# A change to a kernel

A Trainium2 kernel in Tile. Each change is traced through the code before it is run; then its result is given, and at the end why.

## The inputs

From the reference program:

~~~python
D_MODEL = 1024
BATCH = 1
SEQ = 512
DEPTH = 2
GRID_W = 64
CTX_LEN = 256
D_MIX = D_MODEL
F_GROUPS = 4
F_GROUP_DIM = 64
F_WIDTH = F_GROUPS * F_GROUP_DIM
MLA_HEADS = 8
QK_NOPE_DIM = 64
QK_ROPE_DIM = 32
V_HEAD_DIM = 64
MLA_WIDTH = MLA_HEADS * V_HEAD_DIM
Q_LORA_RANK = 256
KV_LORA_RANK = 128
CONV_WIDTH = D_MIX - F_WIDTH - MLA_WIDTH
CONV_KERNEL = 31
D_IN = F_WIDTH + Q_LORA_RANK + KV_LORA_RANK + QK_ROPE_DIM + 2 * CONV_WIDTH
SPLITS = (F_WIDTH,
          F_WIDTH + Q_LORA_RANK,
          F_WIDTH + Q_LORA_RANK + KV_LORA_RANK,
          F_WIDTH + Q_LORA_RANK + KV_LORA_RANK + QK_ROPE_DIM)
D_FF = 4 * D_MODEL
N_MOD = 6
ROPE_BASE = 10000.0
ROPE_AXIS_DIM = QK_ROPE_DIM // 2
ATTN_SCALE = (QK_NOPE_DIM + QK_ROPE_DIM) ** -0.5
Q_BLOCK = 128
EPS = 1e-6
kernel_name = "hybrid_fourier_mla_conformer_dit"
_drawn_inputs = setup_inputs
def setup_inputs(seed: int = 0) -> dict:
    key = jax.random.key(seed)
    ks = jax.random.split(key, 24)
    f32 = jnp.float32
    L = DEPTH
    def nrm(k, shape, scale):
        return jax.random.normal(k, shape, f32) * scale
    return {
        "x": nrm(ks[0], (BATCH, SEQ, D_MODEL), 1.0),
        "c": nrm(ks[1], (BATCH, D_MODEL), 1.0),
        "ctx": nrm(ks[2], (BATCH, CTX_LEN, D_MODEL), 1.0),
        "c_ctx": nrm(ks[3], (D_MODEL,), 1.0),
        "w_mod": nrm(ks[4], (L, D_MODEL, N_MOD * D_MODEL), 0.5 * D_MODEL ** -0.5),
        "b_mod": nrm(ks[5], (L, N_MOD * D_MODEL), 0.01),
        "norm1_g": 1.0 + nrm(ks[6], (L, D_MODEL), 0.05),
        "w_in": nrm(ks[7], (L, D_MODEL, D_IN), D_MODEL ** -0.5),
        "q_norm_g": 1.0 + nrm(ks[8], (L, Q_LORA_RANK), 0.05),
        "w_uq": nrm(ks[9], (L, Q_LORA_RANK, MLA_HEADS * (QK_NOPE_DIM + QK_ROPE_DIM)), Q_LORA_RANK ** -0.5),
        "kv_norm_g": 1.0 + nrm(ks[10], (L, KV_LORA_RANK), 0.05),
        "w_ukv": nrm(ks[11], (L, KV_LORA_RANK, MLA_HEADS * (QK_NOPE_DIM + V_HEAD_DIM)), KV_LORA_RANK ** -0.5),
        "w_fourier": nrm(ks[12], (L, F_WIDTH, F_WIDTH), F_WIDTH ** -0.5),
        "w_dw": nrm(ks[13], (L, CONV_KERNEL, CONV_WIDTH), CONV_KERNEL ** -0.5),
        "b_dw": nrm(ks[14], (L, CONV_WIDTH), 0.01),
        "conv_ln_g": 1.0 + nrm(ks[15], (L, CONV_WIDTH), 0.05),
        "conv_ln_b": nrm(ks[16], (L, CONV_WIDTH), 0.01),
        "w_pw2": nrm(ks[17], (L, CONV_WIDTH, CONV_WIDTH), CONV_WIDTH ** -0.5),
        "w_o": nrm(ks[18], (L, D_MIX, D_MODEL), D_MIX ** -0.5),
        "norm2_g": 1.0 + nrm(ks[19], (L, D_MODEL), 0.05),
        "w_mlp1": nrm(ks[20], (L, D_MODEL, D_FF), D_MODEL ** -0.5),
        "w_mlp2": nrm(ks[21], (L, D_FF, D_MODEL), D_FF ** -0.5),
        "final_norm_g": 1.0 + nrm(ks[22], (D_MODEL,), 0.05),
    }
def setup_inputs(seed=0):
    import zlib
    import numpy as np
    out = dict(_drawn_inputs(seed))
    spreads = {}
    factors = {'ctx': 5.358,
     'b_mod': 2.717,
     'norm1_g': 5.255,
     'q_norm_g': 8.0,
     'kv_norm_g': 8.0,
     'b_dw': 8.0,
     'conv_ln_g': 7.186,
     'conv_ln_b': 8.0}
    for name, (base, spread) in spreads.items():
        noise = np.random.default_rng([zlib.crc32(name.encode()), seed]).standard_normal(out[name].shape)
        drawn = base * np.exp(spread * noise) if base else spread * noise
        out[name] = __import__('jax').numpy.asarray(drawn.astype(out[name].dtype))
    for name, factor in factors.items():
        out[name] = (out[name] * factor).astype(out[name].dtype)
    return out
~~~

## The kernel

This version passes the check below. Parts that the changes do not touch are left out, as marked.

~~~python
import contextlib
import numpy as np
import concourse.bass as bass
import concourse.bacc as bacc
import concourse.tile as tile
from concourse import mybir
from concourse.bass_utils import run_bass_kernel_spmd
F32 = mybir.dt.float32
F32R = mybir.dt.float32r
BF16 = mybir.dt.bfloat16
AF = mybir.ActivationFunctionType
ALU = mybir.AluOpType
AX = mybir.AxisListType
PSUM = bass.MemoryType.PSUM
P = 128
D = 1024
KT = D // P
S = 512
C = 256
T = S + C
DEPTH = 2
H = 8
EPS = 1e-6
SCALE = 96.0 ** -0.5
DFF = 4096
TAPS = 31
# ... lines 27 to 39 stand in the diff
               ("lng", 2), ("lnb", 2), ("wdw", 2 * TAPS)):
    for _l in range(DEPTH):
        _V[_n, _l] = (_nv, _w)
        _nv += _w
_V["gf", 0] = (_nv, 8)
_nv += 8
NV = _nv
def body(tc, A, out):
    nc = tc.nc
    V, SC, PE, GP, SY = nc.vector, nc.scalar, nc.tensor, nc.gpsimd, nc.sync
    cnt = [0]
    def f(ap):
        return ap.bitcast(F32)
    def nm(s):
        cnt[0] += 1
        return f"{s}{cnt[0]}"
    def pool(name, **kw):
        cm = tc.tile_pool(name=nm(name), bufs=1, **kw)
        p = cm.__enter__()
        return p, lambda: cm.__exit__(None, None, None)
    cst, cst_close = pool("cst")
    wp, wp_close = pool("wp")
# ... lines 62 to 64 left out
    def ps():
        return psp.tile([P, 1024], F32, tag="ps", name=nm("ps"), bufs=2)
    def psb():
        return psp.tile([P, 1024], F32, tag="pv", name=nm("pv"), bufs=1)
    def pst():
        return psp.tile([P, 512], F32, tag="tr", name=nm("tr"), bufs=2)
    def psr():
        rot[0] += 1
        return psb() if rot[0] % 3 == 0 else ps()
    def tmp(n=T):
        return tp.tile([P, T], F32, tag="t", name=nm("t"), bufs=4)[:, :n]
# ... lines 76 to 92 left out
    wcfg = {"raw": [(wp, 2)], "hl": [(wp, 2)], "i": 0}
    def load_w(src, n, dst=None, tag="hl", bufs=2):
        i = wcfg["i"]
        wcfg["i"] += 1
        rp, rb = wcfg["raw"][i % len(wcfg["raw"])]
        raw = rp.tile([P, 1024], F32, tag="raw", name=nm("raw"), bufs=rb)[:, :n]
        SY.dma_start(raw, src)
        if dst is None:
            dst, bufs = wcfg["hl"][i % len(wcfg["hl"])]
        w = dst.tile([P, 2, n], F32R, tag=tag, name=nm(tag), bufs=bufs)
        SC.activation(w[:, 0], raw, AF.Copy)
        GP.tensor_tensor(w[:, 1], raw, f(w[:, 0]), ALU.subtract)
        return w
    def mm(o, l, r, start, stop):
        PE.matmul(o, lhsT=l, rhs=r, start=start, stop=stop)
    def mm3(outs, whi, wlo, first, last):
        for o, ah, al in outs:
            mm(o, whi, ah, first, False)
            mm(o, whi, al, False, False)
        for o, ah, al in outs:
            mm(o, wlo, ah, False, last)
    def rstd_cols(sqs, nt, n):
        pt = pst()
        for t in range(nt):
            for i, sq in enumerate(sqs):
                mm(pt[:, 2 * t:2 * t + 2], sq[:, t * P:(t + 1) * P], ones, i == 0, i == len(sqs) - 1)
        var = small(nt)
        V.tensor_scalar(var, pt[:, 0:2 * nt:2], 1.0 / n, EPS, ALU.mult, ALU.add)
        rs = small(nt)
        GP.tensor_tensor(rs, var, mhalf[:, :nt], ALU.pow)
        return rs
    def bcast(rs, nt, pt):
        for t in range(nt):
            mm(pt[:, t * P:(t + 1) * P], rs[:, t:t + 1].to_broadcast([P, P]), ident, True, True)
        return pt
    def add_square(acc, src, first):
        if first:
            SC.activation(acc, src, AF.Square)
        else:
            s = tmp(acc.shape[-1])
            SC.activation(s, src, AF.Square)
            V.tensor_tensor(acc, acc, s, ALU.add)
# ... lines 135 to 140 stand in the diff
            if next(g, 0) == 0:
                bg.remove(g)
    def norm_chain(xt, acc, seg, l, w, h):
        a, b, v = seg
        n = b - a
        rs = rstd_cols([q(a, b) for q in acc], n // P, D)
        yield 1
        bc = bcast(rs, n // P, pst())
        for k in range(KT):
            if k == KT // 2:
                yield 1
            t = tmp(n)
            V.scalar_tensor_tensor(t, xt(k, a, b), av[l][v][:, 8 * w + k:8 * w + k + 1], bc[:, :n],
                                   ALU.mult, ALU.mult)
            sh = mod[l][v][:, 24 * w + k:24 * w + k + 1]
            hi, lo = h(k, 0, a, b), h(k, 1, a, b)
            SC.activation(hi, t, AF.Identity, bias=sh)
# ... lines 158 to 164 stand in the diff
        yield 1
        bc = bcast(rs, n // P, pst())
        def scaled(k):
            t = tmp(n)
            V.scalar_tensor_tensor(t, xt(k, a, b), av[l][v][:, 8 + k:9 + k], bc[:, :n], ALU.mult, ALU.mult)
            return t, mod[l][v][:, 24 + k:25 + k]
        for k in range(KT) if half == 0 else ():
# ... lines 172 to 195 stand in the diff
        n = b - a
        rs = rstd_cols([q(a, b) for q in acc], n // P, D)
        yield 1
        bc = bcast(rs, n // P, pst())
        for k in range(KT):
            o = op.tile([P, n], F32, tag="o", name=nm("o"), bufs=8)
            V.scalar_tensor_tensor(o, xt(k, a, b), vc("gf", 0, k), bc[:, :n], ALU.mult, ALU.mult)
            SY.dma_start(out[:, k, a:b], o)
        yield 1
    def lin(ws, h, parts, m=P, hook=None):
        pts = [psr() for _ in ws]
        o0 = parts[0][0]
        for k in range(KT):
            for w, pt in zip(ws, pts):
                mm3([(pt[:m, a - o0:b - o0], h(k, 0, a, b), h(k, 1, a, b)) for a, b, _ in parts],
                    w[:, 0, k * m:(k + 1) * m], w[:, 1, k * m:(k + 1) * m], k == 0, k == KT - 1)
            if hook is not None:
                hook(k)
        return pts
    def silu_(t, n):
        s = tmp(n)
        SC.activation(s, t, AF.Sigmoid)
        V.tensor_tensor(t, t, s, ALU.mult)
    def open_mods(nw, later=False, side="left"):
        p, close = pool("bc", side=side)
        c = p.tile([P, 2, D], F32, name=nm("cb"))
        SY.dma_start(c, A["crow"].to_broadcast([P, 2, D]))
        def go():
            for v in range(2):
                for h in range(2):
                    silu_(c[:, v, h * 512:h * 512 + 512], 512)
        if later:
            late.append(go)
        else:
            go()
        return p, c, close, nw, p, [None]
    def mod_group(o, l, g, nv=2):
        p, c, _, nw, mp = o[:5]
        w = (mp.tile([P, D], F32, tag="mw", name=nm("mw"), bufs=nw) if nw else
             wp.tile([P, D], F32, tag="raw", name=nm("raw"), bufs=2))
# ... lines 236 to 248 left out
    def start(h):
        x0, x0_close = pool("x0")
        ws, ws_close = pool("ws")
        xt = x0.tile([P, KT, T], F32, name="x0")
        acc = x0.tile([P, T], F32, name="sq0")
        silu_(cpp.rearrange("p a b -> p (a b)"), 2 * KT)
        pt = psb()
        gens = [norm_chain(lambda k, a, b: xt[:, k, a:b], [lambda a, b: acc[:, a:b]], s, 0, 0, h) for s in ((0, S, 0), (S, T, 1))]
        for n in range(4):
            pr = ps()
            for kh in range(2):
                w = ws.tile([P, 2048], F32, tag="wm", name=nm("wm"), bufs=3)
                SY.dma_start(w, A["wmod0"][n, kh])
                if n < 3:
                    for k in range(KT)[(2 * n + kh) * 3 // 2:(2 * n + kh + 1) * 3 // 2]:
                        SY.dma_start(xt[:, k, 0:S], A["x"][:, k, 0:S])
                        add_square(acc[:, 0:S], xt[:, k, 0:S], k == 0)
                if n == 0 and kh == 1:
                    SY.dma_start(vec, A["vec"])
                    SY.dma_start(ident, A["ident"])
                for k in range(4):
                    mm(pr[0:2, 0:512], cpp[:, 4 * kh + k], w[:, k * 512:k * 512 + 512], kh + k == 0, kh + k == 4)
            rows = ws.tile([2, 512], F32, tag="rows", name=nm("rows"), bufs=2)
            V.tensor_copy(rows, pr[0:2, 0:512])
            for j in range(4):
                mm(pt[:, 8 * n + 2 * j:8 * n + 2 * j + 2], rows[:, j * P:(j + 1) * P], ident[0:2, 0:2], True, True)
            if n == 2:
                next(gens[0])
        ex, ex_close = pool("ex", side="right")
        wcfg.update(raw=[(wp, 2), (wp, 2), (ex, 1)], hl=[(wp, 2), (wp, 2), (ex, 1)], i=0)
        w0 = [load_w(A["wint"][0, i], 1024) for i in range(2)]
        SY.dma_start(xt[:, :, S:T], A["x"][:, :, S:T])
        for v in range(2):
            V.tensor_tensor(mod[0][v][:, 0:16], pt[:, v:32:2], vc("bmod", 0)[:, 0:16], ALU.add)
            set_a(0, 0, v)
        ws_close()
        next(gens[0])
        next(gens[0])
        for k in range(KT):
            add_square(acc[:, S:T], xt[:, k, S:T], k == 0)
        bg.append(gens[1])
        return x0_close, w0, ex_close
# ... lines 291 to 297 stand in the diff
        pag = lin(w0, h, seg[:1], hook=lambda k: tick() if k in (1, 4, 5) else None)
        x_close()
        mx, mx_close = pool("mx")
        cq = [mx.tile([P, 2, nq], F32R, name=nm("cq")) for _ in range(2)]
        ckv = mx.tile([P, 2, T], F32R, name=nm("ckv"))
        kE = mx.tile([P, 2, T], F32R, name=nm("kE"))
        kO = mx.tile([P, 2, T], F32R, name=nm("kO"))
        tab = mx.tile([P, 2, nq], F32, name=nm("tab"))
        acc2 = mx.tile([P, 2, nq], F32, name=nm("ac"))
        accs = [acc2[:, ct] for ct in range(2)]
        units = [(hd, qt) for hd in range(H) for qt in range(nq // P)]
        nu, uh = len(units), nq // P
        kw, uq, heads, kfs, ya, po, ptiles, ptT, yc, y32 = ({} for _ in range(10))
        cv, cv_close = pool("cv")
        us = []
        for ct in range(2):
            us.append([cv.tile([P, b - a + 2 * PAD], F32, name=nm("u")) for a, b, _ in seg])
            for (a, b, v) in seg:
                V.memset(us[ct][v][:, 0:PAD], 0.0)
                V.memset(us[ct][v][:, PAD + b - a:], 0.0)
        def glu(ct, pa, pg, parts):
            o0 = parts[0][0]
            for a, b, v in parts:
                n = b - a
                sg = tmp(n)
                SC.activation(sg, pg[:, a - o0:b - o0], AF.Sigmoid)
                V.tensor_tensor(us[ct][v][:, PAD:PAD + n], pa[:, a - o0:b - o0], sg, ALU.mult)
                V.tensor_scalar(accs[ct][:, a:b], us[ct][v][:, 0:n], vc("wdw", l, ct * TAPS), vc("bdw", l, ct),
                                ALU.mult, ALU.add)
        glu(0, *pag, seg[:1])
        if not last:
            glu(0, *lin(w0, h, seg[1:]), seg[1:])
        SY.dma_start(tab, A["tab"][:, :, :nq])
        pa, = lin([load_w(A["wint"][l, 2], 1024)], h, seg)
        pg, = lin([load_w(A["wint"][l, 3], 1024)], h, seg)
# ... lines 333 to 378 left out
        pt, = lin([load_w(A["wint"][l, 4], 1024)], h, segall, **mid)
        bg.append(kv_chain(pt))
        tick()
        pt, = lin([load_w(A["wkr"][l], 512)], h, segall, 64, **mid)
# ... lines 383 to 391 left out
        wcfg.update(raw=[(wp, 2)], hl=[(wp, 2)])
        mods = open_mods(2, False, "right") if l == 0 else None
# ... lines 394 to 404 left out
        for t0 in range(0, ntok, 2):
            pt = psr()
            for t in range(t0, t0 + 2):
                o = pt[:, (t - t0) * 512:(t - t0) * 512 + 256]
                c0 = t * P
                for k in range(KT):
                    w = wz[k // 4]
                    r = slice((k % 4) * 256, (k % 4) * 256 + 256)
                    hi, lo = h(k, 0, c0, c0 + P), h(k, 1, c0, c0 + P)
# ... lines 414 to 417 left out
            src = pt.rearrange("p (t n) -> p t n", t=2)[:, :, 0:256]
# ... lines 419 to 425 left out
        def make_v():
            wv = kw.pop("v")
            for t in range(6):
# ... lines 429 to 434 left out
                if t % 2:
                    d, src = vt[:, t - 1:t + 1], pt.rearrange("p (t n) -> p t n", t=2)
# ... lines 437 to 465 left out
        wf = wp.tile([P, 1024], F32, tag="raw", name=nm("wf"), bufs=2)[:, :512].rearrange("p (k n) -> p k n", k=2)
        SY.dma_start(wf, A["wf"][l])
        wab = []
        pt = psr()
# ... lines 470 to 472 left out
        for ab in range(2):
            w = unit().rearrange("p h n -> p (h n)")[:, :1024].rearrange("p (h k n) -> p h k n", h=2, k=2)
            src = pt[:, ab * 512:ab * 512 + 512].rearrange("p (k n) -> p k n", k=2)
# ... lines 476 to 479 left out
        for m in range(2):
            cs = slice(m * P, m * P + P)
            for t0, nt, tb, n, lst in ((0, 4, ztab, HCOL, abx),) + (() if last else ((4, 2, ctab, C, abc),)):
# ... lines 483 to 488 left out
                src = pt.rearrange("p (t n) -> p t n", t=2)[:, :, 0:n]
# ... lines 490 to 499 left out
        for m in range(2):
            cs = slice(m * P, m * P + P)
# ... lines 502 to 580 left out
        mark = [None]
# ... lines 582 to 599 left out
        def transposed(i):
# ... lines 601 to 605 left out
            for ka, kb in ((0, 3), (3, 6)) if k0 == 0 else ((4, 6),):
# ... lines 607 to 609 left out
                src = tr[:, 0:(kb - ka) * P].rearrange("p (k q) -> p k q", q=P)
# ... lines 611 to 614 left out
        def weighted(g, half):
# ... lines 616 to 623 left out
            for kt in kts[half * n:half * n + n]:
                st = qg % 2 == 0 and kt == kts[0]
                sp = qg >= 1 and kt == 5
# ... lines 627 to 641 left out
        for i in range(nu + LAG):
# ... lines 643 to 654 left out
            if LT <= i < nu + LT:
                transposed(i - LT)
            j = i - LAG
            if 0 <= j < nu:
# ... lines 659 to 661 left out
            if i == uh:
                bg.append(conv_tail())
            tick()
            if 12 <= i < nu and i % 2 == 0 and gate:
                with tc.issue_after(mark[0]):
                    mod_half(mods, 0, *gate.pop(0))
        at_close()
        if mods:
            mods[2]()
        mx_close()
        return ys + [ya[p] for p in range(4)] + [yc[0], yc[1]]
    hy, hy_close = pool("hy", side="right")
    def unit():
        return hy.tile([P, 2, T], F32R, tag="y", name=nm("y"), bufs=KT)
    def h_of(tiles):
        return lambda k, hl, a, b: tiles[k][:, hl, a:b]
    h = h_of([unit() for _ in range(KT)])
    x_close, w0, ex_close = start(h)
    for l in range(DEPTH):
# ... lines 681 to 687 stand in the diff
            acc = rx.tile([P, T], F32, name="acc")
            resx = rx.tile([P, KT, S], F32, name="resx")
            rc, rc_close = pool("rc")
            resc = rc.tile([P, KT, C], F32, name="resc")
            res = (resx, resc)
        wo = [load_w(A["wo"][l, m], 1024) for m in range(2)]
        if l == 0:
# ... lines 695 to 701 stand in the diff
            mwp, mwp_close = pool("mwp")
            modo = mods[:3] + (4, mwp)
        def rescols(k, a, b):
            return resc[:, k, a - S:b - S] if a >= S else resx[:, k, a:b]
        sq_last, mark = {}, [None]
        sums = [lambda a, b: acc[:, a:b], lambda a, b, q=sq_last: q[a, b]]
        def update(pt, m, gate, cols, first, l=l):
            o0 = cols[0][0]
            for a, b, v in cols:
                r = res[v][:, m, a - S * v:b - S * v]
                mark[0] = V.scalar_tensor_tensor(r, pt[:, a - o0:b - o0],
                                                 mod[l][v][:, gate * 8 + m:gate * 8 + m + 1], r, ALU.mult, ALU.add).ins
                if first == "last":
                    sq_last[a, b] = tmp(b - a)
# ... lines 716 to 801 stand in the diff
        def load_pair(p, i):
# ... lines 803 to 833 stand in the diff
            V.tensor_tensor(sw[:, 1], sw[:, 0], r1[:, 0], ALU.subtract)
            V.tensor_tensor(sw[:, 2], r1[:, 1], sw[:, 1], ALU.subtract)
            V.tensor_tensor(r2[:, 0], r1[:, 0], r2[:, 0], ALU.subtract)
            src = {1: (r1[:, 0], GP), 6: (sw[:, 1], V), 5: (sw[:, 0], GP), 7: (r2[:, 0], V), 2: (r1[:, 1], GP),
# ... lines 838 to 856 stand in the diff
                    done.add("p1")
                for name, j, k, d, x in sums:
                    if name not in done and j in done and k in done:
# ... lines 860 to 913 stand in the diff
        else:
            for v in range(2):
                set_a(1, 0, v)
# ... lines 917 to 923 stand in the diff
            for _ in range(2):
                next(gens[1])
            op_close()
        wx_close()
        if mods:
            mods[2]()
        ml_close()
        wcfg.update(raw=[(wp, 2)], hl=[(wp, 2)], i=0)
        if not last:
            next(gens[0])
            bg.append(gens[1])
            x_close = rc_close
            ex, ex_close = pool("ex", side="right")
            wcfg.update(raw=[(wp, 2), (wp, 2), (ex, 1)], hl=[(wp, 2), (wp, 2), (ex, 1)], i=0)
            w0 = [load_w(A["wint"][1, i], 1024) for i in range(2)]
# ... lines 939 to 941 left out
def _hl(t):
# ... lines 943 to 945 left out
    hi = u.view(np.float32)
    return hi, (t - hi).astype(np.float32)
# ... lines 948 to 953 left out
def _dft_table(n, m):
    c, s = _dft(n, m)
    t = np.stack([np.stack(_hl(x)) for x in (c, s)])
    return t.reshape(2, 2, n // P, P, m).transpose(3, 2, 1, 0, 4)
# ... lines 958 to 988 left out
def _ktiles(w):
    k, n = w.shape
    return w.reshape(k // P, P, n).transpose(1, 0, 2).reshape(P, -1)
def _layout(i):
# ... lines 993 to 995 left out
    cc = np.stack([i["c"][0], i["c_ctx"]])
    r["crow"] = cc.reshape(1, 2, D)
    r["cpp"] = cc.reshape(2, KT, P).transpose(2, 1, 0)
    wm = i["w_mod"]
    r["wmod0"] = wm[0, :, :2048].reshape(2, 4, P, 4, 512).transpose(3, 0, 2, 1, 4).reshape(4, 2, P, 2048)
    r["wmodT"] = wm.transpose(0, 2, 1).reshape(DEPTH, 48, P, D)
    vec = np.zeros((P, NV), np.float32)
    def put(n, l, a):
        o, w = _V[n, l]
        vec[:, o:o + w] = a.reshape(P, w)
    for l in range(DEPTH):
        for n, k in (("bmod", "b_mod"), ("g1", "norm1_g"), ("g2", "norm2_g"), ("qg", "q_norm_g"), ("kvg", "kv_norm_g"),
                     ("bdw", "b_dw"), ("lng", "conv_ln_g"), ("lnb", "conv_ln_b")):
            put(n, l, _cols(i[k][l]))
        put("wdw", l, i["w_dw"][l].reshape(TAPS, 2, P).transpose(2, 1, 0))
    put("gf", 0, _cols(i["final_norm_g"]))
    r["vec"] = vec
    win, wkr, winz, wuq, wkn, wv, wf, wpw, wo, w1, w2 = ([] for _ in range(11))
    sw = np.concatenate([np.arange(16, 32), np.arange(0, 16)])
    for l in range(DEPTH):
        w = i["w_in"][l]
        a0, g0, kv, kr = 672, 928, 512, 640
        win.append(np.stack([_ktiles(w[:, s:s + P]) for s in (a0, g0, a0 + P, g0 + P, kv, 256, 256 + P)]))
        wkr.append(_ktiles(np.concatenate([w[:, kr:kr + 32], w[:, kr + sw]], 1)))
        winz.append(np.stack([_ktiles(w[k * 512:k * 512 + 512, 0:256]) for k in range(2)]))
        u = i["w_uq"][l].reshape(256, H, 96)
        heads = []
        for h in range(H):
            no, ro, rs = u[:, h, :64], u[:, h, 64:], u[:, h, 64 + sw]
            heads.append(_ktiles(np.concatenate([no, ro, rs] if h % 2 == 0 else [ro, rs, no], 1)))
        wuq.append(np.stack(heads))
        kv = i["w_ukv"][l].reshape(P, H, P)
        wkn.append(kv[:, :, :64].reshape(P, 512))
        wv.append(np.stack([kv[:, 4 * p:4 * p + 4, 64:].reshape(P, 256) for p in range(2)]))
        wf.append(i["w_fourier"][l].reshape(2, P, 256).transpose(1, 0, 2))
# ... lines 1031 to 1045 stand in the diff
    return {k: np.ascontiguousarray(v, dtype=np.float32) for k, v in r.items()}
def kernel(**inputs):
    ins = _layout({k: np.asarray(v) for k, v in inputs.items()})
    nc = bacc.Bacc("TRN2", target_bir_lowering=False, num_devices=1)
    aps = {n: nc.dram_tensor(f"in_{n}", a.shape, F32, kind="ExternalInput").ap() for n, a in ins.items()}
    out = nc.dram_tensor("out_y", (P, KT, S), F32, kind="ExternalOutput").ap()
    with tile.TileContext(nc) as tc:
        body(tc, aps, out)
    r = run_bass_kernel_spmd(nc, [{f"in_{n}": a for n, a in ins.items()}], core_ids=[0])
    y = np.asarray(r.results[0]["out_y"])
    return np.ascontiguousarray(y.transpose(1, 0, 2).reshape(D, S).T)[None]
~~~

## The check

Each version is built for the chip and then run in the instruction-level simulator with its race detector on. The run must end, and the outputs must be finite and agree with the reference within bounds. A version can fail by a data race, a semaphore race, a deadlock, NaN or inf, wrong values, a read of memory that it has not written, or a refusal by the build. The simulator fills memory that was never written with NaN and refuses most reads of bytes that still belong to an earlier tile. Tile gives a tile its slot at its first write; tiles of one tag take their slots in the order in which the code first writes them, while other ready work may be reordered; a deadlock over slots is found when the kernel is built.

## Change 1, to the kernel above

~~~diff
--- before.py
+++ after.py
@@ -27,13 +27,15 @@
 PAD = TAPS // 2
 HALF = S // 2 + 1
 HCOL = HALF + 1
-FC = 4
-NCH = DFF // (FC * P)
 NPAIR = DFF // (2 * P)
-NPRE = 6
-SPLIT = (3, 3)
-WINO = (False, True)
+N2 = S // 2
 _PAIRED = [j + NPAIR * e for j in range(NPAIR) for e in range(2)]
+CP = (1, 2)
+NPRE = (3, 6)
+SPLIT = (5, 3)
+HS = (3, 4)
+MM = 3
+BB = (3, 4)
 _V = {}
 _nv = 0
 for _n, _w in (("bmod", 48), ("g1", 8), ("g2", 8), ("qg", 2), ("kvg", 1), ("bdw", 2),
@@ -135,6 +137,7 @@
     def set_a(l, w, v):
         V.scalar_tensor_tensor(av[l][v][:, 8 * w:8 * w + 8], mod[l][v][:, 24 * w + 8:24 * w + 16], 1.0,
                                vc("g1" if w == 0 else "g2", l), ALU.add, ALU.mult)
+    segall = [(0, S, 0), (S, T, 1)]
     bg, late = [], []
     def tick():
         for g in list(bg):
@@ -158,7 +161,7 @@
             V.scalar_tensor_tensor(lo, t, sh, f(hi), ALU.add, ALU.subtract)
         yield 1
     anchor = [None, None]
-    def forms_chain(half, xt, acc, seg, l, fb, ft, keep):
+    def forms_chain(half, xt, acc, seg, l, fb, fu, fx, kp):
         a, b, v = seg
         n = b - a
         rs = rstd_cols([q(a, b) for q in acc], n // P, D)
@@ -172,24 +175,28 @@
             if k == 4:
                 yield 1
             t, sh = scaled(k)
-            SC.activation(fb[k][:, 0], t, AF.Identity, bias=sh)
-            V.scalar_tensor_tensor(fb[k][:, 1], t, sh, f(fb[k][:, 0]), ALU.add, ALU.subtract)
-            GP.tensor_tensor(keep[:, k], f(fb[k][:, 0]), f(fb[k][:, 1]), ALU.add)
+            hi, lo = (fb[k % 4][:, hl, k // 4] for hl in range(2))
+            SC.activation(hi, t, AF.Identity, bias=sh)
+            V.scalar_tensor_tensor(lo, t, sh, f(hi), ALU.add, ALU.subtract)
         for kk in range(4) if half == 1 else ():
             if kk == 2:
                 yield 1
+            bb = kp.tile([P, 2, n], F32, tag="bb", name=nm("bb"), bufs=BB[l])
+            GP.tensor_tensor(bb, f(fb[kk][:, 0]), f(fb[kk][:, 1]), ALU.add)
             tt = f(unit()).rearrange("p h n -> p (h n)")[:, :5 * n].rearrange("p (t n) -> p t n", t=5)
             b12 = tmp(n)
             for k, d in ((kk, b12), (kk + 4, tt[:, 4])):
                 t, sh = scaled(k)
                 SC.activation(d, t, AF.Identity, bias=sh)
-            for d, x, y in ((0, b12, keep[:, kk]), (2, tt[:, 4], b12), (1, tt[:, 4], tt[:, 0]),
-                            (3, keep[:, kk + 4], tt[:, 1])):
+            for d, x, y in ((0, b12, bb[:, 0]), (2, tt[:, 4], b12), (1, tt[:, 4], tt[:, 0]), (3, bb[:, 1], tt[:, 1])):
                 V.tensor_tensor(tt[:, d], x, y, ALU.subtract)
-            anchor[0] = SC.activation(ft[kk][:, 0], tt, AF.Copy).ins
-            lo = (V if kk % 2 else GP).tensor_tensor(ft[kk][:, 1], tt, f(ft[kk][:, 0]), ALU.subtract).ins
-            if kk % 2 == 0:
-                anchor[1] = lo
+            if fu[kk] is None:
+                fu[kk] = unit().rearrange("p h n -> p (h n)").rearrange("p (h t n) -> p h t n", h=2, t=3)
+            for d, src in ((fu[kk], tt[:, 0:3]), (fx[kk], tt[:, 3:5])):
+                anchor[0] = SC.activation(d[:, 0], src, AF.Copy).ins
+                lo = (V if kk % 2 else GP).tensor_tensor(d[:, 1], src, f(d[:, 0]), ALU.subtract).ins
+                if kk % 2 == 0:
+                    anchor[1] = lo
         yield 1
     def out_chain(xt, acc, seg, op):
         a, b, _ = seg
@@ -291,7 +298,6 @@
     def mixer(l, h, x_close, w0, ex_close):
         last = l == DEPTH - 1
         nq = S if last else T
-        segall = [(0, S, 0), (S, T, 1)]
         seg = segall[:1] if last else segall
         def ytile():
             return unit()[:, :, :nq]
@@ -681,7 +687,8 @@
         last = l == DEPTH - 1
         nq = S if last else T
         whole = [(0, S, 0)] if last else [(0, S, 0), (S, T, 1)]
-        parts = [(0, 256, 0), (256, 512, 0)] if last else whole
+        halves = [(0, N2, 0), (N2, S, 0)]
+        parts = halves if last else whole
         Y = h_of(mixer(l, h, x_close, w0, ex_close))
         if l == 0:
             rx, rx_close = pool("rx")
@@ -695,7 +702,7 @@
             SY.dma_start(resx, A["x"][:, :, 0:S])
             SY.dma_start(resc, A["x"][:, :, S:T])
         ml, ml_close = pool("ml")
-        wcfg.update(raw=[(ml, 3)], hl=[(wp, 2)] if WINO[l] else [(ml, 2), (wp, 2)], i=0)
+        wcfg.update(raw=[(ml, 3)], hl=[(wp, 2)], i=0)
         mods = None
         if l == 0:
             mods = open_mods(1)
@@ -716,86 +723,60 @@
                     SC.activation(sq_last[a, b], r, AF.Square)
                 elif first is not None:
                     add_square(acc[:, a:b], r, first)
-        wo_mods = [24, 32, 25, 33, 26, 34, 27, 35, 28, 36, 29, 37, 30, 38, 31, 39]
+        wo_mods = [24, 32, 25, 33, 26, 34, 27, 35, 28, 36, 29, 37, 30, 38, 31, 39, *range(40, 48)]
         NW = KT - SPLIT[l]
         for m in range(KT):
             if m >= 2:
                 wo.append(load_w(A["wo"][l, m], 1024))
-            cols = whole if m < NW else parts[:1]
+            cols = whole if m < NW else halves[:1] + whole[1:]
             pt, = lin([wo[m]], Y, cols)
             update(pt, m, 2, cols, m == 0 if m < KT - 1 else "last")
             if mods:
-                for _ in range(3 if m < NW else 1):
+                for _ in range(3):
                     if wo_mods:
                         mod_group(modo, 0, wo_mods.pop(0))
         if mods:
             mwp_close()
+            mods[2]()
+            mods = None
         for v in range(len(whole)):
             set_a(l, 1, v)
         h2p, h2_close = pool("h2")
-        if WINO[l]:
-            n2 = nq // 2
-            kp, kp_close = pool("kp")
-            fb = [h2p.tile([P, 2, n2], F32R, name=nm("fb")) for _ in range(KT)]
-            ft = [h2p.tile([P, 2, 5, n2], F32R, name=nm("ft")) for _ in range(4)]
-            keep = kp.tile([P, KT, n2], F32, name=nm("keep"))
-            gens = [forms_chain(hf, rescols, sums, c, l, fb, ft, keep) for hf, c in enumerate(parts)]
-        else:
-            h2 = h_of([h2p.tile([P, 2, nq], F32R, name=nm("h2")) for _ in range(KT)])
-            gens = [norm_chain(rescols, sums, c, l, 1, h2) for c in parts]
+        kp, kp_close = pool("kp")
+        fb = [h2p.tile([P, 2, 2, N2], F32R, name=nm("fb")) for _ in range(4)]
+        fx = [h2p.tile([P, 2, 2, N2], F32R, name=nm("fx")) for _ in range(4)]
+        fu = [h2p.tile([P, 2, 3, N2], F32R, name=nm("fu")) if last else None for _ in range(4)]
+        gens = [forms_chain(hf, rescols, sums, c, l, fb, fu, fx, kp) for hf, c in enumerate(halves)]
+        if not last:
+            hc = [h2p.tile([P, 2, C], F32R, name=nm("hc")) for _ in range(KT)]
+            gens.append(norm_chain(rescols, sums, segall[1], l, 1, lambda k, hl, a, b: hc[k][:, hl]))
         nh = sum(b for _, b in wcfg["hl"])
         again = sorted(range(NW, KT), key=lambda m: m < KT - nh)
         for i, m in enumerate(again):
             w = wo[m] if m >= KT - nh else load_w(A["wo"][l, m], 1024)
-            pt, = lin([w], Y, parts[1:])
-            update(pt, m, 2, parts[1:], "last" if m == again[-1] else False)
-            if i < 2:
-                next(gens[0])
-        next(gens[0], 0)
+            pt, = lin([w], Y, halves[1:])
+            update(pt, m, 2, halves[1:], "last" if m == again[-1] else False)
+            next(gens[0], 0)
+            if i > 0 and not last:
+                next(gens[2], 0)
+        for g in gens[0::2]:
+            while next(g, 0):
+                pass
         bg.append(gens[1])
         hid = {}
-        def put_hidden(ht, pt, cols):
-            a, b = cols[0][0], cols[-1][1]
-            r = tmp(b - a)
-            SC.activation(r, pt[:, :b - a], AF.Relu)
-            hf = tmp(b - a)
-            mark[0] = V.scalar_tensor_tensor(hf, pt[:, :b - a], 0.0, r, ALU.max, ALU.mult).ins
-            SC.activation(ht[:, 0, a:b], r, AF.Square)
-            GP.tensor_tensor(ht[:, 1, a:b], hf, f(ht[:, 0, a:b]), ALU.subtract)
-        todo = [(0, g) for g in range(40, 48)] + [(1, g) for g in range(48)] if mods else []
+        todo = [(1, g) for g in range(48)] if not last else []
         def more_mods():
-            if todo:
+            if todo and mods:
                 ll, g = todo.pop(0)
                 with tc.issue_after(mark[0]):
                     mod_group(mods, ll, g, 2 if ll == 0 or g < 16 else 1)
-        def phase_a(c, half):
-            ts = hid.setdefault(c, [])
-            if c + half == 0:
-                w2 = [load_w(A["w1"][l, j], 1024) for j in range(2)]
-                ts += [unit() for j in range(2)]
-                for i, p in enumerate(parts):
-                    pts = lin(w2, h2, [p], hook=(lambda k: tick() if k in (1, 4, 5) else None) if i == 0 else None)
-                    for j in range(2):
-                        put_hidden(ts[j], pts[j], [p])
-            while len(ts) < 2 * half + 2:
-                pt, = lin([load_w(A["w1"][l, c * FC + len(ts)], 1024)], h2, whole)
-                ts.append(unit())
-                put_hidden(ts[-1], pt, whole)
-                more_mods()
-        def down(c, w, mi, cols):
-            pt = psr()
-            o0 = cols[0][0]
-            for k in range(FC):
-                r = slice(k * 256 + mi * P, k * 256 + mi * P + P)
-                ht = hid[c][k]
-                mm3([(pt[:, a - o0:b - o0], ht[:, 0, a:b], ht[:, 1, a:b]) for a, b, _ in cols],
-                    w[:, 0, r], w[:, 1, r], k == 0, k == FC - 1)
-            return pt
-        FORM = {1: lambda kk: (fb[kk][:, 0], fb[kk][:, 1]), 2: lambda kk: (fb[kk + 4][:, 0], fb[kk + 4][:, 1])}
-        for i, q in ((5, 0), (6, 1), (7, 2), (4, 3), (3, 4)):
-            FORM[i] = lambda kk, q=q: (ft[kk][:, 0, q], ft[kk][:, 1, q])
+        FORM = {1: (fb, 0), 2: (fb, 1), 5: (fu, 0), 6: (fu, 1), 7: (fu, 2), 4: (fx, 0), 3: (fx, 1)}
+        def form(i):
+            return lambda kk: tuple(FORM[i][0][kk][:, hl, FORM[i][1]] for hl in range(2))
+        def ctx_rows(o):
+            return lambda kk: (hc[4 * o + kk][:, 0], hc[4 * o + kk][:, 1])
         def block(src, eng=GP):
-            w = ml.tile([P, 2, 512], F32R, tag="hs", name=nm("hs"), bufs=4)
+            w = ml.tile([P, 2, 512], F32R, tag="hs", name=nm("hs"), bufs=HS[l])
             SC.activation(w[:, 0], src, AF.Copy)
             eng.tensor_tensor(w[:, 1], src, f(w[:, 0]), ALU.subtract)
             return w
@@ -803,31 +784,42 @@
             raw = ml.tile([P, 2, 512], F32, tag="raw", name=nm("raw"), bufs=3)
             SY.dma_start(raw, A["w1"][l, 2 * p + i].rearrange("p (k n) -> p k n", k=2))
             return raw
-        def product(i, w, o):
+        def product(w, *outs):
             for kk in range(4):
-                hi, lo = FORM[i](kk)
                 r = slice(kk * P, kk * P + P)
-                mm3([(o, hi, lo)], w[:, 0, r], w[:, 1, r], kk == 0, kk == 3)
-        def put(ht, src, r, a):
-            n = r.shape[-1]
-            SC.activation(ht[:, 0, a:a + n], r, AF.Square)
-            GP.tensor_tensor(ht[:, 1, a:a + n], src, f(ht[:, 0, a:a + n]), ALU.subtract)
+                for o, rows, st, _ in outs:
+                    hi, lo = rows(kk)
+                    mm(o, w[:, 0, r], hi, st and kk == 0, False)
+                    mm(o, w[:, 0, r], lo, False, False)
+                for o, rows, _, sp in outs:
+                    mm(o, w[:, 1, r], rows(kk)[0], False, sp and kk == 3)
         def relu2(s, parts):
             r = tmp(s.shape[-1])
             SC.activation(r, s, AF.Relu)
             mark[0] = V.scalar_tensor_tensor(s, s, 0.0, r, ALU.max, ALU.mult).ins
             for c, ht, a in parts:
-                put(ht, s[:, c], r[:, c], a)
-        def first_products(p, p1, s, pt):
+                n = r[:, c].shape[-1]
+                SC.activation(ht[:, 0, a:a + n], r[:, c], AF.Square)
+                GP.tensor_tensor(ht[:, 1, a:a + n], s[:, c], f(ht[:, 0, a:a + n]), ALU.subtract)
+        first, rest = slice(0, N2), slice(N2, 2 * N2)
+        def first_products(p, st, pt):
             raw = load_pair(p, 0)
             pt.append(psr())
-            a, b = pt[-1][:, 0:n2], pt[-2][:, 512:512 + n2]
-            product(1, block(raw[:, 0]), a)
-            SC.activation(p1, a, AF.Copy)
-            product(2, block(raw[:, 1], V), b)
-            V.tensor_tensor(s, b, p1, ALU.add)
+            a, b = pt[-1][:, 0:N2], pt[-2][:, 512:512 + N2]
+            cj = None if last else pst()[:, :N2]
+            product(block(raw[:, 0]), (a, form(1), True, True), *([] if last else [(cj, ctx_rows(0), True, False)]))
+            SC.activation(st[:, 0], a, AF.Copy)
+            product(block(raw[:, 1], V), (b, form(2), True, True), *([] if last else [(cj, ctx_rows(1), False, True)]))
+            V.tensor_tensor(st[:, 1], b, st[:, 0], ALU.add)
+            if not last:
+                SC.activation(st[:, 2], cj, AF.Copy)
         def pair(p, pre=None):
-            r1, r2 = load_pair(p, 0), load_pair(p, 1)
+            r2 = load_pair(p, 1)
+            cj = {}
+            if not last:
+                cj[4] = pst()[:, :N2]
+                product(block(r2[:, 0]), (cj[4], ctx_rows(0), True, False))
+            r1 = load_pair(p, 0)
             sw = ml.tile([P, 3, 512], F32, tag="sw", name=nm("sw"), bufs=1)
             ht = [unit(), unit()]
             V.tensor_tensor(sw[:, 0], r2[:, 0], r2[:, 1], ALU.add)
@@ -838,19 +830,31 @@
                    3: (sw[:, 2], V), 4: (r2[:, 1], GP)}
             at = {1: (0, 0), 7: (0, 1), 6: (1, 0), 2: (1, 1), 5: (2, 0), 3: (2, 1), 4: (3, 0)}
             pt, o = {}, {}
-            p1, c11 = pre or (tmp(n2), tmp(n2))
-            uvw, s = tmp(3 * n2), tmp(3 * n2)
-            u, v, w = (uvw[:, q * n2:q * n2 + n2] for q in range(3))
-            c12, c21, c22 = (s[:, q * n2:q * n2 + n2] for q in range(3))
+            if pre is None:
+                t = tmp(N2)
+                pre = [t, tmp(N2 if last else 2 * N2)]
+                order = (1, 6, 5, 7, 2, 3, 4)
+                done = set()
+                if not last:
+                    cj[1] = cj[2] = pst()[:, :N2]
+            else:
+                pre = [pre[:, 0], pre[:, 1:].rearrange("p t n -> p (t n)")]
+                order = (6, 5, 7, 3, 4)
+                done = {"p1", "c11"}
+                relu2(pre[1], [(first, ht[0], 0)] + ([] if last else [(rest, ht[0], S)]))
+            p1, c11 = pre[0], pre[1][:, first]
+            uvw, s = tmp(3 * N2), tmp(3 * N2)
+            u, v, w = (uvw[:, q * N2:q * N2 + N2] for q in range(3))
+            c12, c21, c22 = (s[:, q * N2:q * N2 + N2] for q in range(3))
             sums = [("u", 6, "p1", u, p1), ("w", 5, "u", w, u), ("c22", 7, "w", c22, w), ("v", 7, "u", v, u),
                     ("c11", 2, "p1", c11, p1), ("c12", 3, "w", c12, w), ("c21", 4, "v", c21, v)]
-            done = {"p1", "c11"} if pre else set()
-            for i in ((1, 6, 5, 7, 2, 3, 4) if not pre else (6, 5, 7, 3, 4)):
+            for i in order:
                 ti, h = at[i]
                 if ti not in pt:
-                    pt[ti] = psr() if ti < 3 else pst()
-                o[i] = pt[ti][:, h * 512:h * 512 + n2]
-                product(i, block(*src[i]), o[i])
+                    pt[ti] = psr() if ti < 3 or not last else pst()
+                o[i] = pt[ti][:, h * 512:h * 512 + N2]
+                product(block(*src[i]), (o[i], form(i), True, True),
+                        *([(cj[i], ctx_rows(i != 1), i == 1, i != 1)] if i in cj else []))
                 done.add(i)
                 if i == 1:
                     SC.activation(p1, o[1], AF.Copy)
@@ -860,54 +864,73 @@
                         V.tensor_tensor(d, o[j], x, ALU.add)
                         done.add(name)
                         if name == "c11":
-                            relu2(c11, [(slice(0, n2), ht[0], 0)])
-                if pre and len(done) == 4:
-                    relu2(c11, [(slice(0, n2), ht[0], 0)])
-            relu2(s, [(slice(0, n2), ht[0], n2), (slice(n2, 3 * n2), ht[1], 0)])
+                            if not last:
+                                SC.activation(pre[1][:, rest], cj[2], AF.Copy)
+                            relu2(pre[1], [(first, ht[0], 0)] + ([] if last else [(rest, ht[0], S)]))
+            relu2(s, [(first, ht[0], N2), (slice(N2, 3 * N2), ht[1], 0)])
+            if not last:
+                c = tmp(N2)
+                SC.activation(c, cj[4], AF.Copy)
+                relu2(c, [(first, ht[1], S)])
             return ht
-        def phase_w(c, half):
-            if c + half == 0:
-                st = [f(unit()).rearrange("p h n -> p (h n)")[:, :6 * n2].rearrange("p (t n) -> p t n", n=n2)
-                      for _ in range(2)]
-                pt = [psr()]
-                for p in range(NPRE):
-                    pre[p] = [st[p // 3][:, p % 3 * 2 + q] for q in range(2)]
-                    first_products(p, *pre[p], pt)
-                    tick()
-                while bg:
-                    tick()
-            p = 2 * c + half
-            hid.setdefault(c, []).extend(pair(p, pre.pop(p, None)))
+        cp = CP[l]
+        nu = 2 * cp
+        wd = 512 // cp
+        def w2_tiles(ws, m):
+            return [(w, k * wd + m * P - c0, ht) for c, c0, w in ws if c0 <= m * P < c0 + wd
+                    for k, ht in enumerate(hid[c])]
+        def load_w2(c, i, *a):
+            return c, i * wd, load_w(A["w2"][l, c * nu + i], 1024, *a)
+        def down(ws, m, cols):
+            pt = psr()
+            o0 = cols[0][0]
+            ts = w2_tiles(ws, m)
+            for i, (w, r, ht) in enumerate(ts):
+                mm3([(pt[:, a - o0:b - o0], ht[:, 0, a:b], ht[:, 1, a:b]) for a, b, _ in cols],
+                    w[:, 0, r:r + P], w[:, 1, r:r + P], i == 0, i == len(ts) - 1)
+            return pt
         pre = {}
-        phase = phase_w if WINO[l] else phase_a
-        phase(0, 0)
-        phase(0, 1)
-        if WINO[l]:
+        if last:
+            st = [f(unit()).rearrange("p h n -> p (h n)")[:, :6 * N2].rearrange("p (t n) -> p t n", n=N2)
+                  for _ in range((NPRE[l] + 2) // 3)]
+        pt = [psr()]
+        for p in range(NPRE[l]):
+            pre[p] = st[p // 3][:, p % 3 * 2:p % 3 * 2 + 2] if last else kp.tile([P, 3, N2], F32, name=nm("pre"))
+            first_products(p, pre[p], pt)
+            tick()
+        while bg:
+            tick()
+        if last:
             kp_close()
-        for c in range(NCH - 1):
-            for half in range(2):
-                wcfg["raw"] = [(ml, 3)]
-                phase(c + 1, half)
-                if WINO[l]:
-                    wcfg["raw"] = [(wp, 2)]
-                for mp in range(2 * half, 2 * half + 2):
-                    with contextlib.ExitStack() as st:
-                        if WINO[l] and c == 0 and mp < 2:
+        ntail = 2 // cp
+        for p in range(NPAIR):
+            hid.setdefault(p // cp, []).extend(pair(p, pre.pop(p, None)))
+            if not last and p == NPRE[l] - 1:
+                kp_close()
+                mods = open_mods(1, False, "right")
+            c = p // cp - 1
+            if 0 <= c < NPAIR // cp - ntail:
+                for i in (2 * (p % cp), 2 * (p % cp) + 1):
+                    with contextlib.ExitStack() as es:
+                        if p == cp:
                             for a in anchor:
-                                st.enter_context(tc.issue_after(a))
-                        w = load_w(A["w2"][l, c, mp], 1024)
-                    for mi in range(2):
-                        update(down(c, w, mi, whole), 2 * mp + mi, 5, whole, None)
-                    more_mods()
-        c = NCH - 1
+                                es.enter_context(tc.issue_after(a))
+                        w = load_w2(c, i)
+                    for m in range(KT)[i * wd // P:(i + 1) * wd // P]:
+                        update(down([w], m, whole), m, 5, whole, None)
+                    for _ in range(MM):
+                        more_mods()
+        while todo:
+            more_mods()
         h2_close()
         wx, wx_close = pool("wx")
-        w = load_w(A["w2"][l, c, 0], 1024, wp)
-        for mi in range(2):
-            update(down(c, w, mi, whole), mi, 5, whole, mi == 0)
-        ws = [load_w(A["w2"][l, c, mp], 1024, wx, "wx", 3) for mp in range(1, 4)]
+        cs = range(NPAIR // cp - ntail, NPAIR // cp)
+        ws = [load_w2(c, 0) for c in cs]
+        for m in range(2):
+            update(down(ws, m, whole), m, 5, whole, m == 0)
+        ws += [load_w2(c, i, wx, "wx", (nu - 1) * ntail) for i in range(1, nu) for c in cs]
         for m in range(2, KT):
-            update(down(c, ws[m // 2 - 1], m % 2, parts[:1]), m, 5, parts[:1], "last" if m == KT - 1 else False)
+            update(down(ws, m, parts[:1]), m, 5, parts[:1], "last" if m == KT - 1 else False)
         if last:
             op, op_close = pool("op")
             gens = [out_chain(rescols, sums, p, op) for p in parts]
@@ -917,7 +940,7 @@
             h = h_of([unit() for _ in range(KT)])
             gens = [norm_chain(rescols, sums, p, 1, 0, h) for p in parts]
         for m in range(2, KT):
-            update(down(c, ws[m // 2 - 1], m % 2, parts[1:]), m, 5, parts[1:], "last" if m == KT - 1 else False)
+            update(down(ws, m, parts[1:]), m, 5, parts[1:], "last" if m == KT - 1 else False)
             if m in (4, 6):
                 next(gens[0])
         if last:
@@ -1031,15 +1054,13 @@
         wpw.append(_ktiles(i["w_pw2"][l]))
         wo.append(np.stack([_ktiles(i["w_o"][l][:, m * P:(m + 1) * P]) for m in range(KT)]))
         a, b = i["w_mlp1"][l], i["w_mlp2"][l]
-        if WINO[l]:
-            w1.append(np.stack([a[:, m * P:(m + 1) * P].reshape(2, 4, P, P).transpose(0, 2, 1, 3).reshape(2, P, 512)
-                                for m in _PAIRED]).reshape(NPAIR, 2, 2, P, 512).transpose(0, 1, 3, 2, 4)
-                      .reshape(DFF // P, P, 1024))
-            b = b.reshape(DFF // P, P, D)[_PAIRED].reshape(DFF, D)
-        else:
-            w1.append(np.stack([_ktiles(a[:, m * P:(m + 1) * P]) for m in range(DFF // P)]))
-        w2.append(np.stack([np.stack([_ktiles(b[c * 512:(c + 1) * 512, m * 256:(m + 1) * 256])
-                                      for m in range(4)]) for c in range(NCH)]))
+        w1.append(np.stack([a[:, m * P:(m + 1) * P].reshape(2, 4, P, P).transpose(0, 2, 1, 3).reshape(2, P, 512)
+                            for m in _PAIRED]).reshape(NPAIR, 2, 2, P, 512).transpose(0, 1, 3, 2, 4)
+                  .reshape(DFF // P, P, 1024))
+        b = b.reshape(DFF // P, P, D)[_PAIRED].reshape(DFF, D)
+        k, n = 2 * P * CP[l], 512 // CP[l]
+        w2.append(np.stack([_ktiles(b[c * k:(c + 1) * k, m * n:(m + 1) * n])
+                            for c in range(NPAIR // CP[l]) for m in range(D // n)]))
     for n, v in (("wint", win), ("wkr", wkr), ("winz", winz), ("wuq", wuq), ("wkn", wkn), ("wv", wv), ("wf", wf),
                  ("wpw", wpw), ("wo", wo), ("w1", w1), ("w2", w2)):
         r[n] = np.stack(v)
~~~

### Trace

1. The hunks in order.
 - Constants: FC, NCH and WINO go. N2=256, CP=(1,2), NPRE=(3,6), SPLIT=(5,3), HS=(3,4), MM=3 and BB=(3,4) arrive.
 - `segall` moves up to `body`.
 - `forms_chain` takes fb as [P,2,2,N2] tiles, a rotating tag "bb", and fu/fx in place of ft.
 - Layer setup: `halves`, wcfg hl=[(wp,2)] for both layers, wo_mods extended by 40..47, mods closed before h2.
 - MLP: both layers use pairs; layer 0 carries context columns through `cj` in tag "tr".
 - `pre` is kept in kp for layer 0; mods reopen on the right after pair 2.
 - `load_w2` and `down` are generalised by CP, and `_layout` packs w1 and w2 to match.

2. w2 layout. For layer 0, CP=1 gives k=256, n=512, 16 chunks by 2 column tiles, each `_ktiles` of [256,512] = [P,1024]: 32 tiles. For layer 1, CP=2 gives k=512, n=256, 8 by 4 = 32 tiles. `np.stack(v)` gets equal shapes (2,32,P,1024). Index c*nu+i has nu=2 or 4, matching D//n. Column r = k*wd + m*P - c0 with c0=i*wd: layer 0, i=1, m=5 gives k*512+128, correct. `hid[c]` holds 2*cp hidden tiles in _PAIRED order, and b was permuted the same way. This closes.

3. w1 layout. Per pair, the stack [2 e][2 row o][P][512] is reshaped to (NPAIR,2,2,P,512), where axis 1 is e and axis 2 is o before the transpose to (0,1,3,2,4). So load_pair(p,i) gives output tile i, with [:,0] the top row half and [:,1] the bottom. Thus r1[:,0]=B11, r1[:,1]=B21, r2[:,0]=B12, r2[:,1]=B22. Context for output 1 needs hc[0..3]*B11 + hc[4..7]*B21; in `pair` i=1 uses src r1[:,0] with ctx_rows(False), and i=2 uses r1[:,1] with ctx_rows(True). In `src` the entry 1 is (r1[:,0]) and 2 is (r1[:,1]). Output 2 needs B12 and B22: product(block(r2[:,0])) opens cj[4], and i=4 uses block(r2[:,1]) with ctx_rows(True), start False, stop True. Correct.

4. Does V overwriting r2[:,0] spoil the early block? `V.tensor_tensor(r2[:, 0], r1[:, 0], r2[:, 0], ALU.subtract)` follows block(r2[:,0]) in code order, and the dependency tracker holds the write until ACT and GP have read. That closes.

5. PSUM tags: ps 2×2 banks, pv 2 banks, tr 2 banks = 8. Accumulation is per tile: a start clears the bank's bits, so is a second open group in one bank present? Within `pt[ti]`, h*512 picks a separate 2 KiB bank. `cj` has its own 512-fp32 tile. In `first_products`, a is bank 0 of the new tile and b is bank 1 of the previous; separate banks. No bit is cleared under an open group.

6. tr slots, layer 0 pair without pre: cj[4] takes slot A, cj[1]=cj[2] slot B, each held until evacuated. cj[1]'s last read is at c11 (SC copy), cj[4]'s at the end. pt[3] uses psr as `ti < 3 or not last`, so no third tr. The next pair's cj[4] waits for A or B; both get released. In the pre pairs only cj[4] is taken. Background generators in layer 0 call pst() twice (rstd, bcast), but `while bg: tick()` finishes them before the pairs.

7. During the pre phase: `first_products` takes one pst and releases it inside itself, then tick runs gens[1]. A generator that holds a bcast pst across yields keeps one slot; cj uses the other. With bcast in A, cj of p=1 in B, cj of p=2 follows in tag order A or B; a slot is reused once its reader finishes, and the bcast readers come in program order in later ticks. The pool rotates or picks free: either way the cj for p=2 can take the slot of p=1's cj. gens[1] of half 1: yield 1 after rs; then bcast; loop kk=0,1; yield at 2; kk 2,3; yield. Products p=0, tick (rs), p=1, tick (bcast, kk 0,1), p=2, tick (kk 2,3). The bank-holding bcast does not depend on p=2, because kk 2,3 need only tmp, unit and bb tiles. No cycle through tr.

8. Order of gens. For layer 0, gens = [half0, half1, ctx norm]. SPLIT=5 so NW=3 and again has 5 entries. In the loop m≥3, cols = halves[:1]+whole[1:], i.e. (0,256),(512,768): psum columns 0:256 and 512:768 with o0=0. `lin`'s mm3 over both parts lies in separate banks. `update` with "last" at m=7 sets sq_last[0,256] and sq_last[512,768]. For m<NW with cols=whole, add_square covers acc[:,0:512] and [:,512:768]. m=3..6 pass `m == 0` = False. gens[0] reads acc and sq_last[0,256]; gens[2] reads sq_last[512,768], present. For half 1, update(...,"last" if m == again[-1] else False) writes sq_last[256,512] and acc[256:512]. Closed.

9. Is sq_last read too late in tag "t" (bufs=4)? At m=7, two tmps are allocated, first sq_last[0,256], then sq_last[512,768]. gens[0] starts at i=0 of `again`: `next(gens[0],0)` runs rstd_cols and reads sq_last[0,256]. Before that, update for i=0 uses add_square tmp #3. gens[2] starts at i=1, after update i=1 uses tmp #4. At i=1 gens[0]'s second next runs half 0: k=0..3 scaled, each a tmp, #5 onward. Order at i=1: update tmp #4, then next(gens[0]): bcast, then 4 tmps #5..#8. Their slots need #1 free (sq_last[0,256], read), #2 free: sq_last[512,768], whose only read is `rstd_cols` in gens[2], called after gens[0] in code.

10. Does that give a deadlock? With #2 still held, slots free are those of #1, #3, #4. If any free slot serves, #5..#8 cycle through the other three; each is released once the V write of `lo` has read t. If rotation were strict, #6 would wait for #2, whose reader is a PE matmul later in code; PE does not depend on #6 before it: gens[2]'s rstd matmuls follow lin(i=1), rs and bcast matmuls of gens[0], none of which reads tmp #6. The wait is across engines: V stalls at #6, while PE runs on to gens[2]'s matmul after the bcast matmuls and releases #2. The pst for gens[2]'s rstd needs a tr slot: rs0's pt and bcast0's pt were #A and #B. bcast0 stays held until half 0 ends; rs0's is read by V before #6. So gens[2]'s pst gets rs0's slot, and its matmul reads sq_last and acc[512:768], written earlier. No cycle there; release is not a same-engine inversion.

11. gens[2]'s next step: bcast pst and gens[0]'s bcast. At i=2: next(gens[0]) finishes k 4..7, bcast0 freed; next(gens[2]) allocates bcast2 into a slot. Then `for g in gens[0::2]` drains both: half 0 and context. Half 0's loop writes fb[k%4][:,hl,k//4], all of [P,256], matching n=256. ctx: hc[k][:,hl] has n=C=256. Legal.

12. sq_last[256,512] is written at again[-1] and read by gens[1] in the first tick, after first_products(0), which uses no tmps, but after the drains. With 5 nexts both gens[0] and gens[2] are complete or nearly: gens[2] had 4 nexts (rs, k 0..3, k 4..7, end). The remaining tmps therefore precede it. Closed. Layer 1 has again of 3 entries: gens[0] next three times, then drain; gens[0::2] is only gens[0]. At i=2 gens[0] still has 4 tmps (k 4..7) after sq_last, whose slot is freed at tick; if any free slot serves, they cycle through the other three; yields number rs, k=4, end, so three nexts reach the end. Closed.

13. forms half 1: b12 - B etc. bb[:,0]=block kk top-half, bb[:,1] = top-half kk+4 (fb[:,hl,1] is k//4=1). tt0=b12-bb0, tt2=tt4-b12, tt1=tt4-tt0, tt3=bb1-tt1. The old code had the same with keep[:,kk] and keep[:,kk+4]. fu gets 0,1,2 and fx gets 3,4; FORM 5,6,7→fu 0,1,2; 4→fx 0; 3→fx 1, equal to the old (5,0),(6,1),(7,2),(4,3),(3,4). For layer 0 fu[kk] is a unit() reshaped: 2*768=1536=2*3*256. Good. f(unit()) viewed as 5*256=1280≤1536.

14. Units: tag "y", KT=8 slots. Layer 0: Y holds 8 units; the last lin over Y precedes. Half 1: tt, fu, tt, fu... = 8 units, four tt released, four fu held through layer 0's pairs. Then `ht = [unit(), unit()]` per pair, with CP=1: hid[c-1] used while hid[c] is being made. Held: 4 fu + 2 ht of p-1 + 2 ht of p = 8. The tail: ntail=2, so chunks 14 and 15 are held, 4 units + 4 fu = 8; chunk 13's units are read by down after pair 14, before pair 15's units. Down at p uses c=p-1 and c<14: at p=14, c=13 is consumed. At pair 14, hid 13 (2), 14 (2), fu 4 = 8. At pair 15: 14, 15 and fu = 8. Next-layer h takes 8 units after the tail of first halves: `h = h_of([unit()...])` needs the four fu (free) and others freed; gens write h only on next at m in (4,6), while downs of parts[1:] still read hid 14 and 15. parts for layer 0 is whole: gens[0] is (0,512), gens[1] the context.

15. Test that as a slot question. norm_chain's next at m=4 runs rstd; at m=6 it runs bcast, k=0..3 writes of h(0..3): four units, available from fu. The next `next(gens[0])` for k=4..7 comes after the loop when the last down has read hid. Four slots fit exactly. Layer 1: hid 14/2... cp=2, ntail=1, 8 units of which hid[c] 4 and hid[c-1] 4; st takes 2 units, as NPRE 6 over 3 = 2.

16. Layer 1 units: st 2 units are held until pair 5's pre reads. Pairs 0,1 → hid[0] 4 units; 2+4=6; pair 2 with 2 more = 8, after which hid[0] is downed over p=2 and 3 (c=0 at both), i 0,1 then 2,3. Pair 3 needs 2 more: held are st0 (p 0..2, now free since pair 2's relu2 and p1 reads precede), st1, hid0 4, pair 2's 2: total 7, needing 9 while hid0 is fully read only after p=3's downs. pair(3) allocates ht before those downs: slots free = 8 − (st1 1 + hid0 4 + pair2 2) = 1. So the second `unit()` of pair 3, ht[1], has first writes in relu2(s,...) at the pair's end, whose slot must come from st1 (read by pairs 3,4,5) or hid0 (read by downs after pair 3).

17. Is it really a cycle? The slot for ht[1] of pair 3 waits for hid[0]'s last read, by down(i=2,3) at p=3, coded after. Those downs need PE matmuls, w2 loads and `update`; none reads pair 3's ht[1]. Later blocks on ACT follow the stalled ACT write only in queue order: ht[1]'s ACT Square is written before load_w2's `SC.activation(w[:, 0], raw, AF.Copy)` in code, but ready work may be reordered, so the scheduler places the w2 copies first. Tmp slots: s and r of the stalled relu2 hold 2 of 4; update with first None needs none. The "raw" and "hl" tags on wp and ml are not held by it. The old layer 1 code had the same chunking (FC=4, two pairs per chunk, 2 st units, NPRE 6), with the same count of eight, and passes; the reordering is thus available.

18. Layer 0 tmps in `pair` without pre: t, tmp(2*N2), uvw, s = 4 slots, then relu2's r needs a fifth. relu2(pre[1]) at c11 takes r: t (p1) is read by u and c11. c11 is after i=2, which follows 6, so p1 is dead; r fits. relu2(s): uvw dead. c=tmp: after. pre pairs use fewer: uvw, s, and r. Relu2(pre[1]) comes first of all, r then uvw then s. Closes.

19. Layer 0's pre [P,3,N2]: `pre[:,1:].rearrange` is 512 wide; first is C11, rest is context. relu2 puts rest into ht[0] at S=512..768, and c12 at N2. Good. `mark[0]` is set before more_mods.

20. kp left-stack order: ml, h2p, kp open; h2_close after kp_close. In layer 0 mods reopen on the right and are closed at `if mods: mods[2]()` after wx. ex had closed earlier in the mixer, and hy remains below. `wx_close` precedes mods close on another side, then ml_close. Stack order holds. The first mods: `modo` uses mwp, closed, then mods[2]() closes, all above ml; left LIFO holds.

21. Mods budget: todo 48, MM=3 per w2 tile; 14 chunks ×2×3=84≥48. `mods` opens at p=2, downs begin at p=1 with mods None, so more_mods skips. open_mods(1) gives nw=1 with crow reload. Remainder `while todo: more_mods()` ends since mods is set. Groups 0..15 of layer 1 are computed for both v, as before.

22. Space: ml drops an hl of 2 slots for layer 0, adds hs 3×4 KiB, sw 6 KiB. h2p in layer 0 is fb 16 + fx 16 + hc 16 KiB; formerly h2 48 KiB. kp: bb 3×2 + pre 3×3 = 15 KiB, against mods 8+4+2 KiB at other times. ml has raw 3×4=12, hs 12, sw 6 = 30 KiB, where the old layer 0 had 12 + 2×8 = 28. The total growth is about 2 KiB plus kp's 15 KiB while mods' 14 is absent: net about 3 KiB; the remaining allocations are partly left out, so the total cannot be formed. wx: 3×8 = 24 KiB before for layer 0; now (nu-1)*ntail = 2×8=16 KiB. Layer 1 loses keep (8) for bb (8).

23. Forecast. The riskiest access is the reuse of the eight "y" units with four held as fu; step 14 closes it at exactly eight. Values agree by steps 2, 3 and 13. What remains is the unsummed space and layer 0's slot order under background ticks. A pass is expected.

Verdict before the run: it passes the check (chance of passing: 71 in 100).

### Result

The version passed the check.

## Why change 1 passed

A near version read memory that it had not written, or went out of bounds:

~~~text
RuntimeError: Attempt to read data for sbuf tensor mod00_73 (id: 12) accessed memory that's uninitialized
~~~

From that version to this one:

~~~diff
--- before.py
+++ after.py
@@ -724,5 +724,5 @@
                 elif first is not None:
                     add_square(acc[:, a:b], r, first)
-        wo_mods = [24, 32, 25, 33, 26, 34, 27, 35, 28, 36, 29, 37, 30, 38, 31, 39]
+        wo_mods = [24, 32, 25, 33, 26, 34, 27, 35, 28, 36, 29, 37, 30, 38, 31, 39, *range(40, 48)]
         NW = KT - SPLIT[l]
         for m in range(KT):
@@ -733,5 +733,5 @@
             update(pt, m, 2, cols, m == 0 if m < KT - 1 else "last")
             if mods:
-                for _ in range(3 if m < NW else 2):
+                for _ in range(3):
                     if wo_mods:
                         mod_group(modo, 0, wo_mods.pop(0))
@@ -765,5 +765,5 @@
         bg.append(gens[1])
         hid = {}
-        todo = [(0, g) for g in range(40, 48)] + [(1, g) for g in range(48)] if not last else []
+        todo = [(1, g) for g in range(48)] if not last else []
         def more_mods():
             if todo and mods:
~~~

The place most easily broken is the gate of the second MLP product. `update(down([w], m, whole), m, 5, whole, None)` reads `mod[l][v][:, gate * 8 + m:gate * 8 + m + 1]`, columns 40 to 47 of layer 0. The first such reads come at p=1, where c=0 and its two w2 tiles (i=0 and 1) cover m=0 to 7. There `mods` is still None: it was closed before h2, and `mods = open_mods(1, False, "right")` stands only at p=2 (NPRE[0] - 1). `more_mods` does nothing while `if todo and mods:` fails.

`wo_mods` now ends in `*range(40, 48)`. That makes 24 groups, and `for _ in range(3):` over KT=8 pops exactly 24, all before `mods = None`.

The near version left 40 to 47 in `todo` and popped up to 3×3 + 5×2 = 19, enough for its 16 only. So the gate-5 reads at p=1 came before any write of those columns. Its message names `mod00_73` as uninitialized, likely mod[0][0]; it does not name the reading instruction. The rule is the check's own, a refused read of never-written bytes; the order of writer and reader comes from the code.

On a chip. No chip run of this version is shown, and a pass in the simulator leaves that open.

The trace in hindsight. The forecast was right, but no step decided the real risk. Step 1 noted "wo_mods extended by 40..47" and step 21 noted "downs begin at p=1 with mods None"; none asked who writes columns 40 to 47 before the gate-5 update. Step 23 named the "y" slots instead.

Step 21 is false in "14 chunks ×2×3=84≥48": the chunk at p=1 finds `mods` None, so 13×2×3 = 78 calls can work, still above 48.

Step 22's total rested on left-out lines, and steps 7, 10 and 17 on how slots are picked or work reordered. The pass settles for the build that space suffices and no slot deadlock arises.

To carry over. When a change closes or delays the pool that computes modulation columns, list which columns each later `update` gate reads and check that the groups writing them are popped, by count, before the first read.
